# A change to a kernel

A Trainium2 kernel in Tile. Each change is traced through the code before it is run; then its result is given, and at the end why.

## The inputs

From the reference program:

~~~python
D_MODEL = 1024
BATCH = 1
SEQ = 512
DEPTH = 2
GRID_W = 64
CTX_LEN = 256
EPS = 1e-6
N_MOD = 6
HEAD_DIM = 64
N_Q_HEADS = D_MODEL // 128
N_KV_HEADS = N_Q_HEADS // 4
Q_GROUP = N_Q_HEADS // N_KV_HEADS
Q_W = N_Q_HEADS * HEAD_DIM
KV_W = N_KV_HEADS * HEAD_DIM
Q_BLOCK = 128
ROPE_THETA = 10000.0
ROPE_AXIS_DIM = HEAD_DIM // 2
ROPE_FREQS = ROPE_AXIS_DIM // 2
GMLP_CHUNK = 128
GMLP_GROUPS = 4
GMLP_WIDTH = D_MODEL // 2
GMLP_GROUP_W = GMLP_WIDTH // GMLP_GROUPS
GLA_HEADS = 4
GLA_QK_W = D_MODEL // 4
GLA_V_W = D_MODEL // 2
GLA_DK = GLA_QK_W // GLA_HEADS
GLA_DV = GLA_V_W // GLA_HEADS
GLA_RANK = 16
GLA_TAU = 16.0
GLA_CHUNK = 64
FFN_HIDDEN = 128 * ((8 * D_MODEL // 3 + 127) // 128)
CONV_WIDTH = 3
IN_SPLITS = (GMLP_WIDTH, GMLP_WIDTH, Q_W, KV_W, KV_W, GLA_QK_W, GLA_QK_W, GLA_V_W, GLA_RANK, GLA_RANK, GLA_V_W, D_MODEL, D_MODEL, D_MODEL)
IN_WIDTH = sum(IN_SPLITS)
kernel_name = "hybrid_gated_branch_diffusion_block"
~~~

The reference program's inputs, by name, type and shape:

~~~text
x: float32 [1, 512, 1024]
c: float32 [1, 1024]
ctx: float32 [1, 256, 1024]
c_ctx: float32 [1024]
w_ada: float32 [2, 1024, 6144]
b_ada: float32 [2, 6144]
norm1_g: float32 [2, 1024]
norm2_g: float32 [2, 1024]
w_in: float32 [2, 1024, 6432]
q_norm_g: float32 [2, 64]
k_norm_g: float32 [2, 64]
gmlp_norm_g: float32 [2, 512]
w_spatial: float32 [2, 4, 128, 128]
b_spatial: float32 [2, 4, 128]
w_alpha2: float32 [2, 2, 16, 256]
b_alpha: float32 [2, 2, 256]
gla_norm_g: float32 [2, 512]
w_br_a: float32 [2, 512, 1024]
w_br_b: float32 [2, 512, 1024]
w_br_c: float32 [2, 512, 1024]
w_out: float32 [2, 1024, 1024]
w_ffn_up: float32 [2, 1024, 5632]
conv_w: float32 [2, 3, 5632]
conv_b: float32 [2, 5632]
w_ffn_down: float32 [2, 2816, 1024]
final_norm_g: float32 [1024]
~~~

## The kernel

This version passes the check below. Parts that the changes do not touch are left out, as marked.

~~~python
import math
from contextlib import ExitStack
import numpy as np
import concourse.bass as bass
import concourse.tile as tile
from concourse import mybir
from concourse._compat import with_exitstack
F32 = mybir.dt.float32
F32R = mybir.dt.float32r
I32 = mybir.dt.int32
AF = mybir.ActivationFunctionType
ALU = mybir.AluOpType
PSUM = bass.MemoryType.PSUM
P = 128
D = 1024
KT = 8
TX = 512
TC = 256
TA = TX + TC
# ... lines 20 to 26 left out
C_N1, C_N2, C_BADA, C_QG, C_QGP, C_KG, C_KGP, C_GMG, C_BAL, C_GLG, C_CW, C_CB = (
    0, 8, 16, 64, 65, 66, 67, 68, 72, 76, 80, 80 + 132)
C_LAYER = 80 + 132 + 44
# ... lines 30 to 32 left out
NCV = C_EPS + 2
FB_W = (416, 384, 384)
@with_exitstack
def hybrid_kernel(ctx: ExitStack, tc: tile.TileContext, A: dict, out: bass.AP):
    nc = tc.nc
    V, S, G, TE = nc.vector, nc.scalar, nc.gpsimd, nc.tensor
    cnt = [0]
    ph = ["init"]
    def opened(name, bufs=1, **kw):
        cm = tc.tile_pool(name=name, bufs=bufs, **kw)
        return cm, cm.__enter__()
    def close(cm):
        cm.__exit__(None, None, None)
    def T(pl, shape, tag, dt=F32, bufs=None):
        cnt[0] += 1
        return pl.tile(shape, dt, tag=tag, name=f"{ph[0]}__{tag}_{cnt[0]}", **({} if bufs is None else {"bufs": bufs}))
    cp = ctx.enter_context(tc.tile_pool(name="const", bufs=1))
    wp = ctx.enter_context(tc.tile_pool(name="w", bufs=1))
    tp = ctx.enter_context(tc.tile_pool(name="tmp", bufs=1))
    hp = ctx.enter_context(tc.tile_pool(name="h", bufs=1))
    def tmp(w=TA, dt=F32):
        return T(tp, [P, w], "t", dt, bufs=4)
    def ftmp(w=TA, dt=F32):
        return T(tp, [P, w], "f", dt, bufs=2)
    cv = T(cp, [P, NCV], "cv")
    G.dma_start(out=cv, in_=A["cvec"])
    ident = T(cp, [P, P], "ident")
    G.dma_start(out=ident, in_=A["ident"])
    ones = T(cp, [P, 3, P], "ones")
    G.dma_start(out=ones, in_=A["ones"])
    mods = [T(cp, [P, 48, 2], f"mods{l}") for l in range(2)]
    amod = T(cp, [P, 8, 2], "amod")
    def wload(src, n=D):
        raw = T(wp, [P, D], "wr", bufs=3)
        nc.sync.dma_start(out=raw[:, :n], in_=src)
        return raw
    def make_cond(pl):
        cond = T(pl, [P, 2, D], "cond")
        G.dma_start(out=cond[:, 0, :], in_=A["c_row"].partition_broadcast(P))
        G.dma_start(out=cond[:, 1, :], in_=A["cc_row"].partition_broadcast(P))
        for i in range(2):
            for a in (0, 512):
                th = tmp()
                S.activation(th[:, :512], cond[:, i, a:a + 512], AF.Tanh, scale=0.5)
                V.scalar_tensor_tensor(cond[:, i, a:a + 512], th[:, :512], 1.0, cond[:, i, a:a + 512], ALU.add, ALU.mult)
        V.tensor_scalar(out=cond, in0=cond, scalar1=0.5, scalar2=None, op0=ALU.mult)
        return cond
    def ada(pl, cond, l, chunks, nb):
        for ch in chunks:
            for kt in range(KT):
                old, ph[0] = ph[0], f"ada{l}"
                j = ch * 8 + kt
                w = T(pl, [P, D], "wa", bufs=nb)
                nc.sync.dma_start(out=w, in_=A["w_ada"][l, j])
                for i in range(2):
                    junk = T(pl, [P, D], "junk", dt=mybir.dt.bfloat16, bufs=1)
                    V.scalar_tensor_tensor(junk, w, 1.0, cond[:, i, :], ALU.mult, ALU.mult,
                                           accum_out=mods[l][:, j, i:i + 1])
                if kt == KT - 1:
                    ada_bias(l, ch)
                ph[0] = old
                yield
    def ada_bias(l, ch):
        c0 = l * C_LAYER + C_BADA + ch * 8
        m = mods[l][:, ch * 8:ch * 8 + 8, :]
        V.tensor_tensor(out=m, in0=m, in1=cv[:, c0:c0 + 8].unsqueeze(2).to_broadcast([P, 8, 2]), op=ALU.add)
    def drain(gen, n=None):
        while n is None or n > 0:
            if next(gen, "end") == "end":
                return
            if n is not None:
                n -= 1
    def ranges(W):
        return [(0, 0, TX)] if W == TX else [(0, 0, TX), (1, TX, TA)]
    def colmm(ps, lhsT, rhs, W):
        for _, a, b in ranges(W):
            TE.matmul(out=ps[:, a:b], lhsT=lhsT, rhs=rhs[:, a:b], start=True, stop=True)
    def rstd_of(ps, n):
        y0 = tmp()
        S.activation(y0[:, :n], ps, AF.Abs_reciprocal_sqrt, bias=cv[:, C_EPS:C_EPS + 1])
        y2 = tmp()
        S.activation(y2[:, :n], y0[:, :n], AF.Square, scale=RS2)
# ... lines 115 to 134 stand in the diff
    def set_amod(l, gcol, scale_ch):
# ... lines 136 to 156 stand in the diff
    def wsplit(raw, n):
        wh = T(wp, [P, 512], "wh", F32R, bufs=3)
# ... lines 159 to 183 stand in the diff
        S.activation(t, t, AF.Tanh, scale=GELU_C * GELU_A)
        V.scalar_tensor_tensor(dst, t, 1.0, ps, ALU.add, ALU.mult)
# ... lines 186 to 192 stand in the diff
    for k in range(KT):
        t = T(xin, [P, TA], "xin", bufs=8)
        nc.sync.dma_start(out=t, in_=A["xc"][:, k, :])
        xs.append(t)
    condT = T(xin, [P, 2, KT, 2], "condT")
    G.dma_start(out=condT[:, 0], in_=A["condT"])
    S.activation(condT[:, 1], condT[:, 0], AF.Tanh, scale=0.5)
# ... lines 200 to 208 stand in the diff
        w = wload(A["w_ada0"][:, k, :])
# ... lines 210 to 215 stand in the diff
    for k in range(KT):
        TE.transpose(pst[:, 2 * k:2 * k + 2], shr[:, k * P:(k + 1) * P], ident[0:2, 0:2])
# ... lines 218 to 236 stand in the diff
        atok = [T(gvp, [P, 32], "atok", bufs=6) for _ in range(6)]
        al_cm, alp = opened("al%d" % l, side="right")
        wsp = T(alp, [P, 4, P], "wsp")
        G.dma_start(out=wsp, in_=A["wsp"][l])
        bsp = T(alp, [P, 4, P], "bsp")
        G.dma_start(out=bsp, in_=A["bsp"][l])
        v2 = [T(alp, [P, 512], "v2", bufs=6) for _ in range(ntx)]
        ssv = T(alp, [P, 24], "ssv")
        def v_part(ps, c0, n, tok, o0):
            t = tmp()
            gelu2(v2[tok][:, o0:o0 + n], ps[:, c0:c0 + n], t[:, :n])
            for g in range(n // P):
                j = ftmp()
                gg = o0 // P + g
# ... lines 251 to 271 stand in the diff
                    S.copy(out=atok[tk], in_=ps[:, 256:288])
                    v4 = vst[tk].rearrange("p (a b) -> p a b", b=64)
                    src = ps[:, 128:256].rearrange("p (a b) -> p a b", b=64)
                    split(v4[:, 0:4:3, :], v4[:, 1:3, :], src)
                    S.copy(out=gv[tk][:, 0:P], in_=ps[:, 288:416])
# ... lines 277 to 283 stand in the diff
        if l == 0:
            drain(ada0)
# ... lines 286 to 291 stand in the diff
        yc_h, yc_l = [], []
        gla_cm, gp = opened("gla%d" % l)
        a1T = T(gp, [32, TA], "a1T")
        w2 = T(gp, [32, 4, P], "w2")
        G.dma_start(out=w2, in_=A["w2"][l])
        amask = T(gp, [P, 2, P], "amask", I32)
        G.dma_start(out=amask, in_=A["amask"])
        smask = T(gp, [P, TA], "smask", mybir.dt.bfloat16)
        G.memset(smask, 1.0)
        G.memset(smask[:, ::64], 0.0)
        at = T(psb, [P, 1024], "big")
        for tk in range(6):
            TE.transpose(at[0:32, tk * P:(tk + 1) * P], atok[tk], ident)
        S.copy(out=a1T, in_=at[0:32, :TA])
        def gla_decay(pair):
            ep, em, dcs = [], [], []
            for hd in (2 * pair, 2 * pair + 1):
                pz = T(psb, [P, 1024], "big")
                colmm(pz, w2[:, hd, :], a1T, TA)
                ba = cv[:, lc + C_BAL + hd:lc + C_BAL + hd + 1]
                e_ = T(gp, [P, TA], "E+", bufs=3)
                z_ = T(gp, [P, TA], "E-", bufs=3)
                S.activation(e_, pz[:, :TA], AF.Abs, bias=ba)
                V.tensor_scalar(out=z_, in0=pz[:, :TA], scalar1=ba, scalar2=0.0, op0=ALU.add, op1=ALU.min)
                S.activation(e_, e_, AF.Exp, scale=-1.0)
                ep.append(e_)
                em.append(z_)
            for z_, e_ in zip(em, ep):
                S.activation(e_, e_, AF.Ln, bias=1.0)
            for z_, e_ in zip(em, ep):
                V.tensor_tensor(out=z_, in0=z_, in1=e_, op=ALU.subtract)
                V.tensor_tensor_scan(z_[0:64], smask[0:64], z_[0:64], 0.0, ALU.mult, ALU.add)
                V.tensor_tensor_scan(z_[64:128, ::-1], smask[64:128], z_[64:128, ::-1], 0.0, ALU.mult, ALU.add)
                S.activation(e_, z_, AF.Exp, scale=1.0 / 16)
                S.activation(z_, z_, AF.Exp, scale=-1.0 / 16)
# ... lines 327 to 332 left out
        first = gla_decay(0)
        ph[0] = f"L{l}gmlp"
# ... lines 335 to 337 left out
        V.tensor_scalar(out=ssv[:, :n4], in0=ssv[:, :n4], scalar1=1.0 / P, scalar2=4 * EPS, op0=ALU.mult, op1=ALU.add)
        S.activation(rv[:, :n4], ssv[:, :n4], AF.Abs_reciprocal_sqrt)
        S.activation(rw[:, :n4], rv[:, :n4], AF.Square, scale=RS2)
        V.tensor_tensor(out=rw[:, :n4], in0=rw[:, :n4], in1=ssv[:, :n4], op=ALU.mult)
        V.scalar_tensor_tensor(rv[:, :n4], rw[:, :n4], 1.5, rv[:, :n4], ALU.subtract, ALU.mult, reverse0=True)
        for tk in range(ntx):
            V.tensor_tensor(out=v2[tk].rearrange("p (g c) -> p g c", c=P), in0=v2[tk].rearrange("p (g c) -> p g c", c=P),
                            in1=rv[:, tk * 4:tk * 4 + 4].unsqueeze(2).to_broadcast([P, 4, P]), op=ALU.mult)
        ya_h, ya_l = [], []
        def gmlp_u(g):
            pu = mtile(psb, wload(A["w_u"][l, g]), KT, hh, hl, W)
            u2 = tmp()
            t = tmp()
            gelu2(u2[:, :W], pu[:, :W], t[:, :W])
            return u2
        def gmlp_f(g, u2):
            pf = T(psb, [P, 1024], "big")
            for tk in range(ntx):
                TE.matmul(out=pf[:, tk * P:(tk + 1) * P], lhsT=v2[tk][:, g * P:(g + 1) * P], rhs=wsp[:, g, :],
                          start=True, stop=True)
            f = ftmp()
            V.scalar_tensor_tensor(f[:, :W].rearrange("p (n i) -> p n i", i=P), pf[:, :W].rearrange("p (n i) -> p n i", i=P),
                                   cv[:, lc + C_GMG + g:lc + C_GMG + g + 1],
                                   bsp[:, g, :].unsqueeze(1).to_broadcast([P, ntx, P]), ALU.mult, ALU.add)
            V.scalar_tensor_tensor(f[:, :W], f[:, :W], 0.5, u2[:, :W], ALU.mult, ALU.mult)
            hi, lo = ytile()
            split(hi, lo, f[:, :W])
            ya_h.append(hi)
            ya_l.append(lo)
        prev = None
        for g in range(4):
            u2 = gmlp_u(g)
            if prev is not None:
                gmlp_f(g - 1, prev)
            prev = u2
        gmlp_f(3, prev)
        close(al_cm)
# ... lines 375 to 381 stand in the diff
                yield
                old, ph[0] = ph[0], f"L{l}{name}"
                if m % 2 == 0:
                    raw = wload(A["w_br"][l, gate * 4 + m // 2])
                py = mtile(psb, raw[:, (m % 2) * 512:(m % 2 + 1) * 512], 4, yh, yl, W)
# ... lines 387 to 396 stand in the diff
                    S.activation(hi, th[:, :W], AF.Identity, scale=0.5)
                    V.scalar_tensor_tensor(lo, th[:, :W], 0.5, hi.bitcast(F32), ALU.mult, ALU.subtract)
                    mo[1].append(hi)
                    mo[2].append(lo)
                ph[0] = old
                yield
        fill = merge("mga", 0, 0, ya_h, ya_l)
        ph[0] = f"L{l}gla"
        gb_cm, gb = opened("glb%d" % l, side="right")
        zb = []
        for i in range(2):
            z = T(gb, [P, 4, P], f"zb{i}")
            G.memset(z, 0.0)
            zb.append(z)
        def gla_pair(pair, dk):
            ep, em, dcs = dk
            pq = mtile(psb, wload(A["w_gq"][l, pair]), KT, hh, hl, W)
            qin, kin = ep, em
            for i in range(2):
                for d in range(2):
                    q_ = ep[i][d * 64:d * 64 + 64, :W]
                    V.scalar_tensor_tensor(q_, pq[i * 64:i * 64 + 64, :W], 0.125, q_, ALU.mult, ALU.mult)
            pk = mtile(psb, wload(A["w_gk"][l, pair]), KT, hh, hl, TA)
            kst = []
            for i in range(2):
                for d in range(2):
                    k_ = em[i][d * 64:d * 64 + 64]
                    V.tensor_tensor(out=k_, in0=pk[i * 64:i * 64 + 64, :TA], in1=k_, op=ALU.mult)
                ks = tmp()
# ... lines 426 to 428 left out
                kst.append(ks)
            yield
            kt_, sl, am_ = [], [], [[], []]
            def attend(i):
                for t0, t1 in ((0, 4), (4, 6))[:len(ranges(W))]:
                    n_ = t1 - t0
# ... lines 435 to 446 left out
            for i in range(2):
                pt = T(psb, [P, 1024], "big")
# ... lines 449 to 459 left out
            def useg(i, cs_):
                ho = (2 * pair + i) * P
                pu = []
# ... lines 463 to 470 left out
            def step(i, pu, c0, r0, c, cn):
                n_ = (c - c0) // 2
                V.scalar_tensor_tensor(sl[i][r0:r0 + 64, cn, :], sl[i][r0:r0 + 64, c, :], dcs[i][r0:r0 + 64, c:c + 1],
                                       pu[c % 2][r0:r0 + 64, n_ * P:(n_ + 1) * P], ALU.mult, ALU.add)
            def ctx_states(i):
                pu = useg(i, [8, 9, 10, 11])
# ... lines 477 to 479 left out
            def x_states(i):
                pu = useg(i, list(range(8)))
# ... lines 482 to 484 left out
            def outp(i):
# ... lines 486 to 495 left out
                sq = tmp()
                S.activation(sq[:, :W], po[:, :W], AF.Square)
                o_s = qin[i]
                V.tensor_scalar(out=o_s[:, :W], in0=po[:, :W], scalar1=cv[:, lc + C_GLG + hd:lc + C_GLG + hd + 1],
                                scalar2=None, op0=ALU.mult)
                return sq
            def onorm(i, sq):
                p2 = T(psb, [P, 1024], "big")
                colmm(p2, ones[:, 2, :], sq, W)
                r = rstd_of(p2[:, :W], W)
                V.tensor_tensor(out=qin[i][:, :W], in0=qin[i][:, :W], in1=r[:, :W], op=ALU.mult)
            def ogate(i):
                hd = 2 * pair + i
                pr = mtile(psb, wload(A["w_r"][l, hd]), KT, hh, hl, W)
                o_s, th = qin[i], kin[i]
                S.activation(th[:, :W], pr[:, :W], AF.Tanh, scale=0.5)
                V.scalar_tensor_tensor(th[:, :W], th[:, :W], 1.0, pr[:, :W], ALU.add, ALU.mult)
                V.scalar_tensor_tensor(o_s[:, :W], o_s[:, :W], 0.5, th[:, :W], ALU.mult, ALU.mult)
                hi, lo = ytile()
                split(hi, lo, o_s[:, :W])
                yc_h.append(hi)
                yc_l.append(lo)
            ctx_states(0)
            yield
            attend(1)
            x_states(0)
            yield
            ctx_states(1)
            yield
            sq0 = outp(0)
            x_states(1)
            yield
            onorm(0, sq0)
            sq1 = outp(1)
            ogate(0)
            onorm(1, sq1)
            ogate(1)
# ... lines 533 to 599 stand in the diff
            t, i, qt = u
            r0, q0 = i * 64, qt * P
            kr = keys(qt)
            c0 = kr[0][0]
            qs = qst[t, i]
            ps = T(psb, [P, 1024], "big")
# ... lines 606 to 646 stand in the diff
            if i == 1 and qt == ntx - 1:
                hi, lo = ytile()
# ... lines 649 to 682 stand in the diff
                drain(ada0, 1)
# ... lines 684 to 725 stand in the diff
            for _, a, b in ranges(W):
                V.scalar_tensor_tensor(ac[:, a + 1:b], pu[:, a:b - 1], cwt[0], ac[:, a + 1:b], ALU.mult, ALU.add)
# ... lines 728 to 734 stand in the diff
            V.scalar_tensor_tensor(th[:, :W], th[:, :W], 1.0, g_, ALU.add, ALU.mult)
            V.scalar_tensor_tensor(th[:, :W], th[:, :W], 0.5, v_, ALU.mult, ALU.mult)
            hi = T(fp, [P, W], "act", F32R, bufs=18)
            lo = T(fp, [P, W], "act", F32R, bufs=18)
# ... lines 739 to 746 stand in the diff
                if j not in acts:
                    up(j)
            if g1 < NH:
                up(g1)
            ah = [acts[j][0] for j in range(g0, g1)]
# ... lines 752 to 763 stand in the diff
                    o_ = tmp()
                    V.scalar_tensor_tensor(o_[:, :b - a], xm[k][:, a:b], cv[:, C_FNG + k:C_FNG + k + 1], r[:, :b - a],
                                           ALU.mult, ALU.mult)
                    nc.sync.dma_start(out=out[:, k, a:b], in_=o_[:, :b - a])
            for n_, part in enumerate([[rg] for rg in rgs] if last else [ranges(W)]):
                for m in range(KT):
                    raw = wload(A["w_dn"][l, m, :, g0 * P:g1 * P], (g1 - g0) * P)
# ... lines 771 to 791 stand in the diff
    L, K, M = w.shape
    return np.ascontiguousarray(
        w.reshape(L, K // P, P, M // P, P).transpose(0, 3, 2, 1, 4).reshape(L, M // P, P, K))
def _pc(v):
    return v.reshape(-1, P).T
def _layout(I):
    I = {k: np.asarray(v) for k, v in I.items()}
    L = 2
    f32 = np.float32
    A = {}
    xc = np.concatenate([I["x"][0], I["ctx"][0]], axis=0)
    A["xc"] = np.ascontiguousarray(xc.T.reshape(KT, P, TA).transpose(1, 0, 2))
# ... lines 804 to 806 left out
    A["w_ada0"] = np.ascontiguousarray(wa[0, :, :D].reshape(KT, P, D).transpose(1, 0, 2))
    cT = np.stack([I["c"].reshape(D), I["c_ctx"].reshape(D)], axis=1)
    A["condT"] = np.ascontiguousarray(cT.reshape(KT, P, 2).transpose(1, 0, 2))
    A["w_ada"] = np.ascontiguousarray(wa.transpose(0, 2, 1).reshape(L, 48, P, D))
    w = I["w_in"]
    o = np.cumsum([0, 512, 512, 512, 128, 128, 256, 256, 512, 16, 16, 512, 1024, 1024, 1024])
    u, v, q, k, vv, gq, gk, gv, af, ab, r, ga, gb, gc = [w[:, :, o[i]:o[i + 1]] for i in range(14)]
    groups = [np.concatenate([v[:, :, 384:], vv, af, ab, gv[:, :, :128]], axis=2), gv[:, :, 128:], v[:, :, :384]]
    for i, g in enumerate(groups):
        n = g.shape[2]
        A["w_fb%d" % i] = np.ascontiguousarray(g.reshape(L, KT, P, n).transpose(0, 2, 1, 3).reshape(L, P, KT * n))
    A["w_u"], A["w_k"], A["w_gq"], A["w_gk"], A["w_r"] = _mt(u), _mt(k)[:, 0], _mt(gq), _mt(gk), _mt(r)
    A["w_k"] = np.ascontiguousarray(A["w_k"])
    perm = np.concatenate([np.concatenate([np.arange(t * 64, t * 64 + 64), np.arange((t + 4) * 64, (t + 4) * 64 + 64)])
                           for t in range(4)])
    A["w_q"] = _mt(q[:, :, perm])
    A["w_g"] = np.concatenate([_mt(ga), _mt(gb), _mt(gc)], axis=1)
# ... lines 824 to 841 left out
    for l in range(L):
# ... lines 843 to 846 left out
        cols.append(_pc(I["gmlp_norm_g"][l]))
        ba = I["b_alpha"][l].reshape(2, 4, 64)
        cols.append(np.concatenate([ba[0].T, ba[1].T], axis=0))
        cols.append(_pc(I["gla_norm_g"][l]))
        for t in range(3):
            cols.append(_pc(I["conv_w"][l, t]))
        cols.append(_pc(I["conv_b"][l]))
    cols.append(_pc(I["final_norm_g"]))
    cols += [np.full((P, 1), EPS, f32), np.full((P, 1), 4 * EPS, f32)]
    A["cvec"] = np.ascontiguousarray(np.concatenate(cols, axis=1).astype(f32, copy=False))
    A["ident"] = np.eye(P, dtype=f32)
# ... lines 858 to 861 left out
    t = np.arange(TX)
    inv = (f32(10000.0) ** (-np.arange(16, dtype=f32) / f32(16))).astype(f32)
    d = np.arange(64)
    pos = np.where((d < 32)[:, None], (t // 64)[None], (t % 64)[None]).astype(f32)
    ang = (pos * inv[d % 16][:, None]).astype(f32)
    sgn = np.where(d % 32 < 16, f32(-1), f32(1))[:, None]
    A["cs"] = np.ascontiguousarray(np.stack([np.tile(np.cos(ang), (2, 1)), np.tile(np.sin(ang) * sgn, (2, 1))],
                                            axis=1).astype(f32))
    j = np.arange(P)[:, None]
    i = np.arange(P)[None]
    same = (j // 64) == (i // 64)
    A["amask"] = np.ascontiguousarray(np.stack([same & (j <= i), same & (j >= i)], axis=1).astype(np.int32))
    return A
def kernel(**inputs):
# ... lines 876 to 882 stand in the diff
    A["spill"] = nc.dram_tensor("spill", (KT, P, TA), F32, kind="Internal").ap()
    A["xsp"] = nc.dram_tensor("xsp", (KT, P, TX), F32, kind="Internal").ap()
    o = nc.dram_tensor("outT", (P, KT, TX), F32, kind="ExternalOutput").ap()
    with tile.TileContext(nc) as tc:
        with tc.manual_schedule(engines={mybir.EngineType.PE}):
            hybrid_kernel(tc, A, o)
    r = _run(nc, [arrays], core_ids=[0])
    y = r.results[0]["outT"]
    return np.ascontiguousarray(y.transpose(2, 1, 0).reshape(1, TX, D))
~~~

## The check

Each version is built for the chip and then run in the instruction-level simulator with its race detector on. The run must end, and the outputs must be finite and agree with the reference within bounds. A version can fail by a data race, a semaphore race, a deadlock, NaN or inf, wrong values, a read of memory that it has not written, or a refusal by the build. The simulator fills memory that was never written with NaN and refuses most reads of bytes that still belong to an earlier tile. Tile gives a tile its slot at its first write; tiles of one tag take their slots in the order in which the code first writes them, while other ready work may be reordered; a deadlock over slots is found when the kernel is built. The race detector takes semaphore waits and drains, with what follows from them, as order. Queue order serves between TensorE's matmuls and transposes, except in the row-tile case below; on another engine it does not order a compute instruction's write after an earlier compute instruction's read, whatever the distance. It also counts as data races, when nothing orders them, two engines on one PSUM bank and 32-partition quadrant, reads included; two matmuls from different row tiles of one tiling mode into one bank and quadrant; and two Pool instructions in which different Q7 cores both read or both write the same 16 partitions, the cores being counted from each operand's start partition. A wait on an engine's compute instruction covers its earlier compute instructions. Most reads of SBUF or PSUM bytes last written under another tensor's name are refused, padding included.

## Change 1, to the kernel above

~~~diff
--- before.py
+++ after.py
@@ -115,20 +115,18 @@
         V.scalar_tensor_tensor(y2[:, :n], ps, EPS, y2[:, :n], ALU.add, ALU.mult)
         V.scalar_tensor_tensor(y0[:, :n], y2[:, :n], 1.5, y0[:, :n], ALU.subtract, ALU.mult, reverse0=True)
         return y0
-    def sumsq(xs, a, b, psb, tag):
-        n = b - a
-        ss = T(tp, [P, TX], "ss", bufs=2)
-        for k in range(KT):
-            if k == 0:
-                S.activation(ss[:, :n], xs[k][:, a:b], AF.Square)
-            else:
-                sq = tmp()
-                S.activation(sq[:, :n], xs[k][:, a:b], AF.Square)
-                V.tensor_tensor(out=ss[:, :n], in0=ss[:, :n], in1=sq[:, :n], op=ALU.add)
-        yield
+    def acc_sq(ss, k, x):
+        n = x.shape[-1]
+        if k == 0:
+            S.activation(ss[:, :n], x, AF.Square)
+        else:
+            sq = tmp()
+            S.activation(sq[:, :n], x, AF.Square)
+            V.tensor_tensor(out=ss[:, :n], in0=ss[:, :n], in1=sq[:, :n], op=ALU.add)
+    def norm_r(ss, n, psb, tag):
         ps = T(psb, [P, 512], tag)
         TE.matmul(out=ps[:, :n], lhsT=ones[:, 0, :], rhs=ss[:, :n], start=True, stop=True)
-        yield rstd_of(ps[:, :n], n)
+        return rstd_of(ps[:, :n], n)
     def htiles():
         return ([T(hp, [P, TA], "hh", F32R, bufs=8) for _ in range(KT)],
                 [T(hp, [P, TA], "hl", F32R, bufs=8) for _ in range(KT)])
@@ -136,21 +134,15 @@
         c = l * C_LAYER + gcol
         V.scalar_tensor_tensor(amod, mods[l][:, scale_ch * 8:scale_ch * 8 + 8, :], 1.0,
                                cv[:, c:c + 8].unsqueeze(2).to_broadcast([P, 8, 2]), ALU.add, ALU.mult)
-    def modulated(l, xs, rg, shift_ch, h, psb, tag):
+    def h_tile(l, x, k, rg, r, shift_ch, h):
         i, a, b = rg
         n = b - a
-        g = sumsq(xs, a, b, psb, tag)
-        next(g)
-        yield
-        r = next(g)
-        for k in range(KT):
-            t = tmp()
-            sh = mods[l][:, shift_ch * 8 + k, i:i + 1]
-            hi, lo = h[0][k][:, a:b], h[1][k][:, a:b]
-            V.scalar_tensor_tensor(t[:, :n], xs[k][:, a:b], amod[:, k, i:i + 1], r[:, :n], ALU.mult, ALU.mult)
-            S.activation(hi, t[:, :n], AF.Identity, bias=sh)
-            V.scalar_tensor_tensor(lo, t[:, :n], sh, hi.bitcast(F32), ALU.add, ALU.subtract)
-        yield
+        t = tmp()
+        sh = mods[l][:, shift_ch * 8 + k, i:i + 1]
+        hi, lo = h[0][k][:, a:b], h[1][k][:, a:b]
+        V.scalar_tensor_tensor(t[:, :n], x[:, a:b], amod[:, k, i:i + 1], r[:, :n], ALU.mult, ALU.mult)
+        S.activation(hi, t[:, :n], AF.Identity, bias=sh)
+        V.scalar_tensor_tensor(lo, t[:, :n], sh, hi.bitcast(F32), ALU.add, ALU.subtract)
     def split(hi, lo, src):
         S.copy(out=hi, in_=src)
         V.tensor_tensor(out=lo, in0=src, in1=hi.bitcast(F32), op=ALU.subtract)
@@ -159,25 +151,34 @@
         wl = T(wp, [P, 512], "wl", F32R, bufs=3)
         split(wh[:, :n], wl[:, :n], raw)
         return wh, wl
-    def mtile(psb, raw, K, hi, lo, rg, apart=False):
+    def wsplits(raw, K):
+        return [wsplit(raw[:, k0 * P:min(k0 + 4, K) * P], min(4, K - k0) * P) for k0 in range(0, K, 4)]
+    def mm3(ps, w, k, K, hi, lo, rg):
+        c = (k % 4) * P
+        a_h, a_l = w[k // 4][0][:, c:c + P], w[k // 4][1][:, c:c + P]
+        f, e = (k == 0), (k == K - 1)
+        for _, a, b in rg:
+            TE.matmul(out=ps[:, a:b], lhsT=a_h, rhs=hi[k][:, a:b], start=f, stop=False)
+            TE.matmul(out=ps[:, a:b], lhsT=a_h, rhs=lo[k][:, a:b], start=False, stop=False)
+        for _, a, b in rg:
+            TE.matmul(out=ps[:, a:b], lhsT=a_l, rhs=hi[k][:, a:b], start=False, stop=e)
+    def mtile_g(psb, raw, K, hi, lo, rg):
         ps = T(psb, [P, 1024], "big")
         if isinstance(rg, int):
             rg = ranges(rg)
-        w = []
-        for k0 in range(0, K, 4):
-            n = min(4, K - k0)
-            w.append(wsplit(raw[:, k0 * P:(k0 + n) * P], n * P))
-        for grp in ([[r] for r in rg] if apart else [rg]):
-            for k in range(K):
-                c = (k % 4) * P
-                a_h, a_l = w[k // 4][0][:, c:c + P], w[k // 4][1][:, c:c + P]
-                f, e = (k == 0), (k == K - 1)
-                for _, a, b in grp:
-                    TE.matmul(out=ps[:, a:b], lhsT=a_h, rhs=hi[k][:, a:b], start=f, stop=False)
-                    TE.matmul(out=ps[:, a:b], lhsT=a_h, rhs=lo[k][:, a:b], start=False, stop=False)
-                for _, a, b in grp:
-                    TE.matmul(out=ps[:, a:b], lhsT=a_l, rhs=hi[k][:, a:b], start=False, stop=e)
+        w = wsplits(raw, K)
+        for k in range(K):
+            mm3(ps, w, k, K, hi, lo, rg)
+            if k % 4 == 3 and k < K - 1:
+                yield
         return ps
+    def mtile(*a):
+        g = mtile_g(*a)
+        while True:
+            try:
+                next(g)
+            except StopIteration as e:
+                return e.value
     def gelu2(dst, ps, t):
         S.activation(t, ps, AF.Square)
         V.scalar_tensor_tensor(t, t, 1.0 / GELU_A, ps, ALU.add, ALU.mult)
@@ -186,7 +187,7 @@
     spill, xsp = A["spill"], A["xsp"]
     ph[0] = "start"
     cond_cm, condp = opened("cond0")
-    x_cm, xin = opened("xin", side="right")
+    x_cm, xin = opened("xin")
     psn_cm, psn = opened("psn", bufs=1, space=PSUM)
     cond = make_cond(condp)
     xs = []
@@ -200,9 +201,12 @@
     V.scalar_tensor_tensor(condT[:, 0], condT[:, 1], 1.0, condT[:, 0], ALU.add, ALU.mult)
     V.tensor_scalar(out=condT[:, 0], in0=condT[:, 0], scalar1=0.5, scalar2=None, op0=ALU.mult)
     h = htiles()
-    nrm = [modulated(0, xs, rg, 0, h, psn, f"n{rg[0]}") for rg in ranges(TA)]
-    for g in nrm:
-        next(g)
+    sss = []
+    for _, a, b in ranges(TA):
+        ss = T(xin, [P, TX], "ss", bufs=2)
+        for k in range(KT):
+            acc_sq(ss, k, xs[k][:, a:b])
+        sss.append(ss)
     ada0 = ada(condp, cond, 0, (1, 2, 4), 3)
     psh = T(psn, [P, 1024], "psh")
     for k in range(KT):
@@ -210,6 +214,7 @@
         for a in (0, 512):
             TE.matmul(out=psh[0:2, a:a + 512], lhsT=condT[:, 0, k, :], rhs=w[:, a:a + 512], start=(k == 0), stop=(k == 7))
         drain(ada0, 1)
+    rr = [norm_r(sss[i], b - a, psn, f"n{i}") for i, a, b in ranges(TA)]
     shr = T(xin, [2, D], "shr")
     S.copy(out=shr, in_=psh[0:2, :])
     pst = T(psn, [P, 512], "pst")
@@ -218,19 +223,19 @@
     S.copy(out=mods[0][:, 0:8, :], in_=pst[:, 0:16].rearrange("p (k c) -> p k c", c=2))
     ada_bias(0, 0)
     set_amod(0, C_N1, 1)
-    for g in nrm:
-        drain(g)
+    xres = xs
     close(psn_cm)
-    close(x_cm)
     for l in range(2):
         W = TA if l == 0 else TX
         ntx = 6 if l == 0 else 4
         lc = l * C_LAYER
         hh, hl = h
         ph[0] = f"L{l}fb"
-        yp_cm, yp = opened("y%d" % l, side="right")
-        vst = [T(yp, [P, 256], "vst", F32R, bufs=6) for _ in range(6)]
-        qgs = T(yp, [P, 2], "qgs")
+        def h_next(k, rg):
+            h_tile(l, xres[k], k, rg, rr[rg[0]], 0, h)
+        vs_cm, vsp = opened("vst%d" % l, side="right")
+        vst = [T(vsp, [P, 256], "vst", F32R, bufs=6) for _ in range(6)]
+        qgs = T(vsp, [P, 2], "qgs")
         V.tensor_scalar(out=qgs, in0=cv[:, lc + C_QG:lc + C_QG + 2], scalar1=0.125, scalar2=None, op0=ALU.mult)
         gv_cm, gvp = opened("gv%d" % l, side="right")
         gv = [T(gvp, [P, 512], "gv", bufs=6) for _ in range(6)]
@@ -251,21 +256,30 @@
                 S.activation(j[:, :P], v2[tok][:, o0 + g * P:o0 + (g + 1) * P], AF.Square,
                              accum_out=ssv[:, tok * 4 + gg:tok * 4 + gg + 1])
         psf_cm, psf = opened("psf%d" % l, bufs=8, space=PSUM)
-        for gi in ((0, 1, 2) if l == 0 else (2, 0, 1)):
+        for gi in (2, 0, 1):
             n = FB_W[gi]
             toks = range(ntx if gi == 2 else 6)
             pss = [T(psf, [P, 512], "fb") for _ in toks]
             for k in range(KT):
                 if k % 2 == 0:
                     raw = wload(A["w_fb%d" % gi][l, :, k * n:(k + 2) * n], 2 * n)
+                if gi == 2:
+                    for rg in ranges(W):
+                        h_next(k, rg)
+                elif gi == 0 and l == 1:
+                    h_next(k, (1, TX, TA))
                 wh, wl = wsplit(raw[:, (k % 2) * n:(k % 2 + 1) * n], n)
+                if gi == 2 and l == 1 and k == 4:
+                    rr.append(norm_r(sss[1], TC, psf, "fb"))
                 for tk in toks:
                     a, b = tk * P, (tk + 1) * P
                     TE.matmul(out=pss[tk][:, :n], lhsT=hh[k][:, a:b], rhs=wh[:, :n], start=(k == 0), stop=False)
                     TE.matmul(out=pss[tk][:, :n], lhsT=hh[k][:, a:b], rhs=wl[:, :n], start=False, stop=False)
                     TE.matmul(out=pss[tk][:, :n], lhsT=hl[k][:, a:b], rhs=wh[:, :n], start=False, stop=(k == 7))
-                if l == 0:
+                if l == 0 and gi < 2:
                     drain(ada0, 1)
+            if gi == 2 and l == 0 or gi == 0 and l == 1:
+                close(x_cm)
             for tk in toks:
                 ps = pss[tk]
                 if gi == 0:
@@ -277,7 +291,10 @@
                     if tk < ntx:
                         v_part(ps, 0, P, tk, 384)
                 elif gi == 1:
-                    S.copy(out=gv[tk][:, P:512], in_=ps[:, :384])
+                    if tk % 2:
+                        S.copy(out=gv[tk][:, P:512], in_=ps[:, :384])
+                    else:
+                        V.tensor_copy(out=gv[tk][:, P:512], in_=ps[:, :384])
                 else:
                     v_part(ps, 0, 384, tk, 0)
         close(psf_cm)
@@ -286,6 +303,7 @@
             close(cond_cm)
         psb_cm, psb = opened("psb%d" % l, bufs=3, space=PSUM)
         psm_cm, psm = opened("psm%d" % l, bufs=2, space=PSUM)
+        yp_cm, yp = opened("y%d" % l)
         def ytile():
             return T(yp, [P, W], "y", F32R, bufs=12), T(yp, [P, W], "y", F32R, bufs=12)
         ph[0] = f"L{l}gla"
@@ -375,7 +393,8 @@
         def merge(name, step, gate, yh, yl, mo=None):
             for m in range(8):
                 old, ph[0] = ph[0], f"L{l}{name}"
-                pg = mtile(psb, wload(A["w_g"][l, gate * 8 + m]), KT, hh, hl, W)
+                pg = yield from mtile_g(psb, wload(A["w_g"][l, gate * 8 + m]), KT, hh, hl, W)
+                ph[0] = f"L{l}{name}"
                 th = ftmp()
                 S.activation(th[:, :W], pg[:, :W], AF.Tanh, scale=0.5)
                 ph[0] = old
@@ -387,10 +406,10 @@
                 V.scalar_tensor_tensor(th[:, :W], th[:, :W], 1.0, py[:, :W], ALU.add, ALU.mult)
                 if step > 0:
                     pv = T(mo[0], [P, W], "pv", bufs=1)
-                    G.dma_start(out=pv[:, :W], in_=spill[m, :, :W])
+                    nc.sync.dma_start(out=pv[:, :W], in_=spill[m, :, :W])
                     V.tensor_tensor(out=th[:, :W], in0=th[:, :W], in1=pv[:, :W], op=ALU.add)
                 if step < 2:
-                    G.dma_start(out=spill[m, :, :W], in_=th[:, :W])
+                    nc.sync.dma_start(out=spill[m, :, :W], in_=th[:, :W])
                 else:
                     hi = T(mo[0], [P, W], "m", F32R, bufs=16)
                     lo = T(mo[0], [P, W], "m", F32R, bufs=16)
@@ -533,67 +552,75 @@
         for pair in range(2):
             dk = first if pair == 0 else gla_decay(1)
             if pair == 1:
-                drain(fill, 1)
+                drain(fill, 2)
             for _ in gla_pair(pair, dk):
-                drain(fill, 1)
+                drain(fill, 2)
         drain(fill)
         close(gla_cm)
         close(gb_cm)
         close(gv_cm)
         ph[0] = f"L{l}att"
         yb_h, yb_l = [], []
-        close(psm_cm)
-        psm_cm, psm = opened("psv%d" % l, bufs=1, space=PSUM)
         att_cm, ap = opened("att%d" % l)
-        cs = T(ap, [P, 2, TX], "cs")
-        G.dma_start(out=cs, in_=A["cs"])
-        def qk_norm_rope(ps, W_, g, gp_):
+        pre_cm, pp = opened("attp%d" % l)
+        cs = T(pp, [P, 2, TX], "cs")
+        nc.sync.dma_start(out=cs, in_=A["cs"])
+        def qk_rope(ps, W_, g, gp_):
             sq = tmp()
             S.activation(sq[:, :W_], ps[:, :W_], AF.Square)
             sh = tmp()
             V.stream_shuffle(sh[:, :TX], ps[:, :TX], SWAP)
-            qn = T(ap, [P, TA], "qn", bufs=1)
+            qn = T(pp, [P, TA], "qn", bufs=2)
             V.scalar_tensor_tensor(qn[:, :TX], ps[:, :TX], g, cs[:, 0, :], ALU.mult, ALU.mult)
             if W_ > TX:
                 V.tensor_scalar(out=qn[:, TX:W_], in0=ps[:, TX:W_], scalar1=g, scalar2=None, op0=ALU.mult)
             V.scalar_tensor_tensor(sh[:, :TX], sh[:, :TX], gp_, cs[:, 1, :], ALU.mult, ALU.mult)
             V.tensor_tensor(out=qn[:, :TX], in0=qn[:, :TX], in1=sh[:, :TX], op=ALU.add)
-            yield
+            return qn, sq
+        def qk_norm(qn, sq, W_):
             p2 = T(psb, [P, 1024], "big")
             colmm(p2, ones[:, 1, :], sq, W_)
             r = rstd_of(p2[:, :W_], W_)
             V.tensor_tensor(out=qn[:, :W_], in0=qn[:, :W_], in1=r[:, :W_], op=ALU.mult)
-            yield qn
-        fill = merge("mgc", 1, 2, yc_h, yc_l, (ap,))
-        pk = mtile(psb, wload(A["w_k"][l]), KT, hh, hl, TA)
-        gk_ = qk_norm_rope(pk, TA, cv[:, lc + C_KG:lc + C_KG + 1], cv[:, lc + C_KGP:lc + C_KGP + 1])
-        next(gk_)
-        pq = mtile(psb, wload(A["w_q"][l, 0]), KT, hh, hl, W)
-        gq_ = qk_norm_rope(pq, W, qgs[:, 0:1], qgs[:, 1:2])
-        next(gq_)
-        kn = next(gk_)
-        khh = []
+        khh = [T(ap, [P, TA], f"khh{i}", F32R) for i in range(2)]
         kl = T(ap, [P, TA], "kl", F32R)
-        for i in range(2):
-            kk = T(ap, [P, TA], f"khh{i}", F32R)
-            for d in range(2):
-                S.copy(out=kk[d * 64:d * 64 + 64], in_=kn[i * 64:i * 64 + 64])
-            khh.append(kk)
-            V.tensor_tensor(out=kl[i * 64:i * 64 + 64], in0=kn[i * 64:i * 64 + 64],
-                            in1=kk[i * 64:i * 64 + 64].bitcast(F32), op=ALU.subtract)
-        drain(fill, 1)
-        qnext = next(gq_)
-        drain(fill, 1)
-        units = [(t, i, qt) for t in range(4) for i in range(2) for qt in range(ntx)]
-        qst, ys, prs, pts = {}, {}, {}, {}
+        qst = {}
+        def kstack(kn):
+            for i in range(2):
+                kk, r = khh[i], slice(i * 64, i * 64 + 64)
+                for d in range(2):
+                    S.copy(out=kk[d * 64:d * 64 + 64], in_=kn[r])
+                V.tensor_tensor(out=kl[r], in0=kn[r], in1=kk[r].bitcast(F32), op=ALU.subtract)
         def qstack(t, qn):
             for i in range(2):
-                qs = T(ap, [P, W], "qs", F32R, bufs=3)
+                qs = T(ap, [P, W], "qs", F32R, bufs=8)
                 r0, r1 = i * 64, 64 - i * 64
                 S.copy(out=qs[r0:r0 + 64], in_=qn[r0:r0 + 64, :W])
                 V.tensor_tensor(out=qs[r1:r1 + 64], in0=qn[r0:r0 + 64, :W], in1=qs[r0:r0 + 64].bitcast(F32),
                                 op=ALU.subtract)
                 qst[t, i] = qs
+        fill = merge("mgc", 1, 2, yc_h, yc_l, (ap,))
+        pend = None
+        for t in range(-1, 4):
+            if t < 0:
+                ps = mtile(psb, wload(A["w_k"][l]), KT, hh, hl, TA)
+                now = qk_rope(ps, TA, cv[:, lc + C_KG:lc + C_KG + 1], cv[:, lc + C_KGP:lc + C_KGP + 1])
+            else:
+                ps = mtile(psb, wload(A["w_q"][l, t]), KT, hh, hl, W)
+                now = qk_rope(ps, W, qgs[:, 0:1], qgs[:, 1:2])
+            if pend is not None:
+                qk_norm(pend[0], pend[1], TA if t == 0 else W)
+                if t == 0:
+                    kstack(pend[0])
+                else:
+                    qstack(t - 1, pend[0])
+            pend = now
+        qk_norm(pend[0], pend[1], W)
+        qstack(3, pend[0])
+        close(pre_cm)
+        run_cm, rp = opened("attr%d" % l)
+        units = [(t, i, qt) for t in range(4) for i in range(2) for qt in range(ntx)]
+        ys, prs, pts = {}, {}, {}
         def keys(qt):
             return [(0, TX), (TX, TA)] if qt < 4 else [(TX, TA)]
         def scores(u):
@@ -606,41 +633,42 @@
             for a, b in kr:
                 TE.matmul(out=ps[:, a:b], lhsT=qs[:, q0:q0 + P], rhs=khh[i][:, a:b], start=True, stop=False)
                 TE.matmul(out=ps[:, a:b], lhsT=qs[r0:r0 + 64, q0:q0 + P], rhs=kl[r0:r0 + 64, a:b], start=False, stop=True)
-            st = T(ap, [P, 4], "st", bufs=6)
+            st = T(rp, [P, 4], "st", bufs=4)
             V.reduce_max(out=st[:, 0:1], in_=ps[:, c0:TA], axis=mybir.AxisListType.X, negate=True)
-            pr = T(ap, [P, TA], "pr", bufs=3)
+            pr = T(rp, [P, TA], "pr", bufs=2)
             S.activation(pr[:, c0:TA], ps[:, c0:TA], AF.Exp, bias=st[:, 0:1], accum_out=st[:, 1:2])
             V.reciprocal(out=st[:, 2:3], in_=st[:, 1:2])
             V.tensor_scalar(out=pr[:, c0:TA], in0=pr[:, c0:TA], scalar1=st[:, 2:3], scalar2=None, op0=ALU.mult)
             prs[u] = pr
         def turn(u):
             t, i, qt = u
-            c0 = keys(qt)[0][0]
-            k0, qq = c0 // P, qt % 2
+            k0, qq = keys(qt)[0][0] // P, qt % 2
             if qq == 0:
-                pts[t, i, qt // 2] = (T(ap, [P, 6, 256], "pt", F32R, bufs=4), T(ap, [P, 6, 256], "pt", F32R, bufs=4))
+                pts[t, i, qt // 2] = (T(rp, [P, 6, 256], "pt", F32R, bufs=4), T(rp, [P, 6, 256], "pt", F32R, bufs=4))
             pth, ptl = pts[t, i, qt // 2]
             pr = prs.pop(u)
-            pt = T(psb, [P, 1024], "big")
-            for kt in range(k0, 6):
-                TE.transpose(pt[:, kt * P:(kt + 1) * P], pr[:, kt * P:(kt + 1) * P], ident)
-            src = pt[:, c0:TA].rearrange("p (k q) -> p k q", q=P)
-            split(pth[:, k0:6, qq * P:(qq + 1) * P], ptl[:, k0:6, qq * P:(qq + 1) * P], src)
+            for ka in range(k0, 6, 3) if k0 == 0 else (k0,):
+                kb = min(ka + 3, 6)
+                pt = T(psm, [P, 512], "sm")
+                for kt in range(ka, kb):
+                    TE.transpose(pt[:, (kt - ka) * P:(kt - ka + 1) * P], pr[:, kt * P:(kt + 1) * P], ident)
+                src = pt[:, :(kb - ka) * P].rearrange("p (k q) -> p k q", q=P)
+                split(pth[:, ka:kb, qq * P:(qq + 1) * P], ptl[:, ka:kb, qq * P:(qq + 1) * P], src)
         def weigh(u):
             t, i, qt = u
             qh = qt // 2
             k0 = keys(qt)[0][0] // P
             r0, r1 = i * 64, 64 - i * 64
             pth, ptl = pts.pop((t, i, qh))
-            pv = T(psm, [P, 512], "sv", bufs=2)
+            pv = T(psm, [P, 512], "sm")
             for kt in range(k0, 6):
                 vv = vst[kt][:, i * P:(i + 1) * P]
                 TE.matmul(out=pv[:, :256], lhsT=vv, rhs=pth[:, kt, :], start=(kt == k0), stop=False)
                 TE.matmul(out=pv[:, :256], lhsT=vv, rhs=ptl[:, kt, :], start=False, stop=(kt == 5))
-            if (t, 0) not in ys:
-                ys[t, 0] = T(ap, [P, W], "yraw", bufs=1)
-            y = ys[t, 0]
-            yo = T(ap, [P, 256], "yo", bufs=1)
+            if t not in ys:
+                ys[t] = T(rp, [P, W], "yraw", bufs=2)
+            y = ys[t]
+            yo = T(rp, [P, 256], "yo", bufs=1)
             S.copy(out=yo[r0:r0 + 64], in_=pv[r1:r1 + 64, :256])
             V.tensor_tensor(out=y[r0:r0 + 64, qh * 256:qh * 256 + 256], in0=pv[r0:r0 + 64, :256],
                             in1=yo[r0:r0 + 64], op=ALU.add)
@@ -649,34 +677,31 @@
                 split(hi, lo, y)
                 yb_h.append(hi)
                 yb_l.append(lo)
-        qstack(0, qnext)
         nu = len(units)
-        gq_ = None
+        due = 0.0
         for s in range(nu + 4):
             if s < nu:
-                t, i, qt = units[s]
-                if i == 1 and qt == 0 and t < 3:
-                    pq = mtile(psb, wload(A["w_q"][l, t + 1]), KT, hh, hl, W)
-                    gq_ = qk_norm_rope(pq, W, qgs[:, 0:1], qgs[:, 1:2])
-                    next(gq_)
-                if i == 1 and qt == 2 and t < 3:
-                    qstack(t + 1, next(gq_))
                 scores(units[s])
             if 0 <= s - 2 < nu:
                 turn(units[s - 2])
-            if s % 2 == 1 and s < nu:
-                drain(fill, 1)
+            if s < nu and units[s][2] < 4:
+                due += 0.75
+                while due >= 1.0:
+                    drain(fill, 1)
+                    due -= 1.0
             if 0 <= s - 4 < nu and units[s - 4][2] % 2 == 1:
                 weigh(units[s - 4])
         drain(fill)
+        close(run_cm)
         close(att_cm)
+        close(vs_cm)
         if l == 0:
-            cond_cm, condp = opened("cond1")
+            cond_cm, condp = opened("cond1", side="right")
             cond = make_cond(condp)
-            ada0 = ada(condp, cond, 0, (3, 5), 1)
-            ada1 = ada(condp, cond, 1, (1, 0, 2, 4, 3, 5), 1)
+            ada0 = ada(condp, cond, 0, (3, 5), 2)
+            ada1 = ada(condp, cond, 1, (1, 0, 2, 4, 3, 5), 2)
         ph[0] = f"L{l}mgb"
-        mp_cm, mp = opened("m%d" % l)
+        mp_cm, mp = opened("m%d" % l, side="right")
         mh, ml = [], []
         for _ in merge("mgb", 2, 1, yb_h, yb_l, (mp, mh, ml)):
             if l == 0:
@@ -684,42 +709,44 @@
         if l == 0:
             drain(ada0)
         close(yp_cm)
-        close(psm_cm)
-        psm_cm, psm = opened("pso%d" % l, bufs=2, space=PSUM)
         ph[0] = f"L{l}wo"
-        x_cm, xpool = opened("x%d" % l, side="right")
+        x_cm, xpool = opened("x%d" % l)
         xm = [T(xpool, [P, W], "x", bufs=8) for _ in range(KT)]
         rgs = ranges(TA) if l == 0 else [(0, 0, 256), (0, 256, 512)]
         set_amod(l, C_N2, 4)
         h = htiles()
-        nrm = [modulated(l, xm, rg, 3, h, psm, "sm") for rg in rgs]
         def resid(m, ps, rg, gate_ch, x0):
             i, a, b = rg
             V.scalar_tensor_tensor(xm[m][:, a:b], ps[:, a:b], mods[l][:, gate_ch * 8 + m, i:i + 1], x0, ALU.mult, ALU.add)
+        sss = [T(xpool, [P, TX], "ss", bufs=2) for _ in rgs]
         for n_, rg in enumerate(rgs):
+            i, a, b = rg
             for m in range(KT):
-                i, a, b = rg
                 ps = mtile(psb, wload(A["w_o"][l, m]), KT, mh, ml, [rg])
                 x0 = ftmp()
-                G.dma_start(out=x0[:, a:b], in_=A["xc"][:, m, a:b] if l == 0 else xsp[m, :, a:b])
+                nc.sync.dma_start(out=x0[:, a:b], in_=A["xc"][:, m, a:b] if l == 0 else xsp[m, :, a:b])
                 resid(m, ps, rg, 2, x0[:, a:b])
-                if n_ == 1 and m == 3:
-                    next(nrm[0])
-                    next(nrm[0])
-                if l == 0:
-                    drain(ada1, 1)
+                acc_sq(sss[n_], m, xm[m][:, a:b])
+                if n_ == 1 and m == 1:
+                    rr = [norm_r(sss[0], rgs[0][2] - rgs[0][1], psm, "sm")]
         close(mp_cm)
-        next(nrm[1])
         ph[0] = f"L{l}ffn"
-        ff_cm, fp = opened("ffn%d" % l)
+        ff_cm, fp = opened("ffn%d" % l, side="right")
         acts = {}
-        def up_half(j, half, mid=None):
+        def up_half(j, half, first=False):
             jj = half * NH + j
             raw = wload(A["w_up"][l, jj])
-            if mid is None:
+            if not first:
                 pu = mtile(psb, raw, KT, h[0], h[1], W)
             else:
-                pu = mtile(psb, raw, KT, h[0], h[1], rgs, apart=True)
+                pu = T(psb, [P, 1024], "big")
+                w = wsplits(raw, KT)
+                for n_, rg in enumerate(rgs):
+                    for k in range(KT):
+                        h_tile(l, xm[k], k, rg, rr[n_], 3, h)
+                        if n_ == 0 and k == 4:
+                            rr.append(norm_r(sss[1], rgs[1][2] - rgs[1][1], psm, "sm"))
+                        mm3(pu, w, k, KT, h[0], h[1], [rg])
             ac = T(fp, [P, W], "ac", bufs=4)
             cwt = [cv[:, lc + C_CW + tap * 44 + jj:lc + C_CW + tap * 44 + jj + 1] for tap in range(3)]
             S.activation(ac, pu[:, :W], AF.Identity, bias=cv[:, lc + C_CB + jj:lc + C_CB + jj + 1], scale=cwt[1])
@@ -728,7 +755,7 @@
                 V.scalar_tensor_tensor(ac[:, a:b - 1], pu[:, a + 1:b], cwt[2], ac[:, a:b - 1], ALU.mult, ALU.add)
             return ac
         def up(j):
-            g_ = up_half(j, 0, True if j == 0 else None)
+            g_ = up_half(j, 0, j == 0)
             v_ = up_half(j, 1)
             th = ftmp()
             S.activation(th[:, :W], g_, AF.Tanh, scale=0.5)
@@ -739,8 +766,7 @@
             split(hi, lo, th[:, :W])
             acts[j] = (hi, lo)
             if l == 0:
-                drain(ada1, 2)
-        next(nrm[1])
+                drain(ada1, 1)
         groups = [(0, 8), (8, 16), (16, 22)]
         for gi, (g0, g1) in enumerate(groups):
             for j in range(g0, g1):
@@ -752,12 +778,9 @@
             al = [acts[j][1] for j in range(g0, g1)]
             last = g1 == NH
             if last and l == 0:
-                h = htiles()
-                nrm = [modulated(1, xm, rg, 0, h, psm, "sm") for rg in rgs]
                 drain(ada1)
-                set_amod(1, C_N1, 1)
-            elif last:
-                nrm = [sumsq(xm, a, b, psm, "sm") for _, a, b in rgs]
+            if last:
+                sss = [T(xpool, [P, TX], "ss", bufs=2) for _ in rgs]
             def final(rg, r):
                 _, a, b = rg
                 for k in range(KT):
@@ -771,21 +794,31 @@
                     ps = mtile(psb, raw, g1 - g0, ah, al, part)
                     for rg in part:
                         resid(m, ps, rg, 5, xm[m][:, rg[1]:rg[2]])
-                    if last and l == 0 and n_ == 0:
-                        G.dma_start(out=xsp[m], in_=xm[m][:, :TX])
-                    if last and n_ == 1 and m == 3:
-                        next(nrm[0])
-                        r = next(nrm[0])
+                    if l == 0 and not last:
+                        drain(ada1, 2)
+                    if not last:
+                        continue
+                    _, a, b = part[0]
+                    acc_sq(sss[n_], m, xm[m][:, a:b])
+                    if l == 0 and n_ == 0:
+                        nc.sync.dma_start(out=xsp[m], in_=xm[m][:, :TX])
+                    if n_ == 1 and m == 2:
+                        rr = [norm_r(sss[0], rgs[0][2] - rgs[0][1], psm, "sm")]
                         if l == 1:
-                            final(rgs[0], r)
-        next(nrm[1])
-        r = next(nrm[1])
+                            final(rgs[0], rr[0])
+        if l == 0:
+            h = htiles()
+            set_amod(1, C_N1, 1)
+            xres = xm
+        else:
+            rr.append(norm_r(sss[1], 256, psm, "sm"))
         if l == 1:
-            final(rgs[1], r)
+            final(rgs[1], rr[1])
         close(ff_cm)
         if l == 0:
             close(cond_cm)
-        close(x_cm)
+        if l == 1:
+            close(x_cm)
         close(psm_cm)
         close(psb_cm)
 def _mt(w):
@@ -876,7 +909,7 @@
     import concourse.bacc as _bacc
     from concourse.bass_utils import run_bass_kernel_spmd as _run
     arrays = _layout(inputs)
-    nc = _bacc.Bacc("TRN2", target_bir_lowering=False, num_devices=1)
+    nc = _bacc.Bacc("TRN2", target_bir_lowering=False, num_devices=1, dynamic_dma_scratch_size=8192)
     A = {}
     for n, a in arrays.items():
         A[n] = nc.dram_tensor(n, a.shape, mybir.dt.from_np(a.dtype), kind="ExternalInput").ap()
~~~

### Trace

1. The diff, in order.
- `sumsq`/`modulated` become `acc_sq`, `norm_r` and `h_tile`. Tag "ss" leaves `tp`; each r is a "t" tile (bufs=4).
- `mtile` is split into `wsplits`, `mm3` and `mtile_g`, which yields once after k=3 when K=8.
- `xin` moves to the left side and stays open into the fb phase. The h tiles are made inside the gi==2 loop (and gi==0 for l=1).
- "vst" gets its own right pool, and the y pool moves left.
- `merge` uses `yield from`; spill DMAs move to sync; drain counts change.
- Attention: q/k work is hoisted into `attp`, "qs" has 8 buffers, "pr" 2, "st" 4, "yraw" 2, and transposes go through "sm" in `psm`.
- wo/ffn: `x` left, `m`/`ffn`/`cond1` right; squares accumulate per m; h is made in the first `up_half`.
- `dynamic_dma_scratch_size=8192`.

2. Pool nesting. At the start the left side holds cond0, xin; psn closes alone in PSUM. In l=0 the right side gains vst, gv, al. After gi==2, `close(x_cm)` pops the left top; later `close(cond_cm)` pops cond0. Then y and gla open left; al closes before glb opens right; gla, glb, gv close in order. att, attp open, attp closes, attr opens, attr and att close, then vst. cond1 and m0 open right, y0 closes left, x0 opens left, m0 closes, ffn0 opens and closes, cond1 closes. x0 alone stays on the left and is closed after gi==0 of l=1, before y1 opens. PSUM closes psm then psb. Every close takes the top of its side.

3. Who writes `rr` and h before they are read? For l=0, `rr` has two entries before `h_next`. At fb l=0, each k runs `h_next` for both ranges before its matmuls. For l=1, `rr` holds one entry from n_==1, m==2 of the last down group. gi==2 uses range (0,0,512) and toks 0..3, columns up to 512 only. `rr.append(...)` comes at k==4, and gi==0 calls `h_next(k, (1, TX, TA))` before toks 4,5 read columns 512..767. gi==1 comes later. `sss[1]` and `xres` lie in x0, closed only after gi==0. All reads are covered.

4. Can the held r tiles starve tag "t" (4 slots)? At the start two `norm_r` calls need y0, y2 twice, four at most. In fb two r and one t are live. At l=1, k==4: rr[0], y0, y2, and a t already consumed by `lo`. Then `v_part` takes one t beside rr[1]. In the first `up_half` the count is the same. In attention new sq, new sh and y0 take three at most; y2 has the fourth, since the pending sq's last reader is the `colmm` whose result y0 reads. No cycle.

5. `amod` and `mods`. The eight startup drains finish chunk 1 before `set_amod(0, C_N1, 1)`. gi 0 and 1 give 16 drains for chunks 2 and 4. Chunks 3 and 5 are drained during mgb. `drain(ada1)` precedes `set_amod(1, C_N1, 1)`, and that follows the last layer-0 `h_tile`.

6. `mtile_g` held across a yield: PSUM and weight slots. The held pg takes one of 3 "big" tiles and its second wh/wl pair takes one of 3 each. A foreign `mtile` needs two wh and two wl: 1+2=3. With pg held, `outp` and `onorm` need one big each. `useg`'s allocations are left out; its `pu[c % 2]` suggests two tiles, which still makes 3 if they are "big". PE keeps written order, so the rest of pg follows. The accumulation halves sit in different banks from foreign tiles, so no foreign start clears their bits. The returned ps arrives through `StopIteration.value` or `yield from`. This closes as far as printed lines show.

7. Two ranges in one bank for l=1: `rgs` is 0:256 and 256:512 of `pu`. The n_ loop is outer, so range 0 finishes k=7 before range 1's start=True. The Trainium skill's PSUM page says that start clears bits and not data, so range 0's finished sums stay. `norm_r` at k==4 writes an "sm" bank, not pu's.

8. "pr" with 2 buffers. At s=2, `scores` makes pr(2) while pr(0), pr(1) are live, and `turn(0)` is written afterwards. Does this lock? PE runs scores(2) matmuls, which need only a big slot and qs/khh/kl, then transposes(0), which need pr(0) and an "sm" slot. Exp(2) waits for pr(0)'s release by those transposes. ScalarE is not manually ordered, so the `split` copies of turn(0) may go ahead of Exp(2). ps(2) stays held meanwhile, plus a possible pg: at most two or three bigs, and nothing before transposes(0) in PE order needs Exp(2). "st" has 4 slots for about three live. It costs time only.

9. `turn` indices: k0=0 gives ka=0,3 with kb=3,6; k0=4 gives ka=4, kb=6, 256 columns. Source and destination are both [P, kb-ka, 128]. "pt" pairs: s=2 makes qh0, s=4 makes qh1, s=5 weighs qh0, s=6 needs qh2: 4 slots suffice. `weigh` takes "sm" after the copies of earlier ones. PSUM is 3*2+2=8 banks; psf is 8 alone; psn is 2+1+1+1=5.

10. SBUF, attention l=0, in bytes. Constants: cv about 2112, ident 512, ones 1536, mods 768, amod 64 = 4992. wp 12288+12288=24576. tp 12288+6144=18432. hp 49152. Base 97152. y 36864; vst 6176; att: khh and kl 9216, qs 24576, pv 3072 = 36864; attr: st 128, pr 6144, pt 24576, yraw 6144, yo 1024 = 38016. Sum 215072 against 229376-8192, about 221,000. The gap is about 6,000, so it fits.

11. Is the halved scratch enough? The remaining Pool DMAs are row loads into 128 partitions and the two broadcasts; the repeated spill, xsp and cs traffic moves to sync. The Trainium skill's DMA page puts the SWDGE rings in this carveout but gives no count that 8 KiB would break. The builder's handling stays an uncertainty.

12. DRAM order. spill and xsp are written and read through tracked `dma_start` calls on sync; same-queue order would not be enough, but Tile puts completion semaphores on the dependency. m's step-1 read precedes its step-1 write through th. xsp is written in l=0 after resid of range 0 and holds all columns :TX, since rgs[0] there is 0:512.

13. Sums of squares. `acc_sq` overwrites at k==0; `norm_r` for sss[0] comes after range 0's eight m; sss[1] is read only after n_=1 ends. `final(rgs[0])` reads columns 0:256, finished; final(rgs[1]) comes after all. `gv` copies by VectorE from PSUM are fp32 and legal. Attention drains: 32 units*0.75=24 steps, 8 m*3, with a full drain after.

14. Weighing: no fault was found. The riskiest access is pr(s) on two slots, closed by PE reaching `TE.transpose(... pr ...)` of turn(s-2) without needing Exp(s). Residual doubt lies in the left-out `useg` allocations, the SBUF margin of about 6 KB and the smaller DMA scratch. The forecast is a pass.

Verdict before the run: it passes the check (chance of passing: 82 in 100).

### Result

The version passed the check.

## Why change 1 passed

A near version deadlocked:

~~~text
DeadlockException: Deadlock detected!
Tile L0att__y_1007_5528 (needed by I-5530, InstTensorCopy from kernel.py::147) is waiting for a slot of tag 'y' of pool 'y0' (bufs=12); all of that tag's slots are held by L0att__y_795_4470, L0att__y_796_4471, L0att__y_901_4999, L0att__y_902_5000, L0gla__y_460_2380, L0gla__y_461_2381, L0gla__y_471_2456, L0gla__y_472_2457, L0gla__y_576_3260, L0gla__y_577_3261, L0gla__y_587_3336, L0gla__y_588_3337.
Tile L0att__yraw_1022_5589 (needed by I-5592, InstTensorTensor from kernel.py::673) is waiting for a slot of tag 'yraw' of pool 'attr0' (bufs=1); all of that tag's slots are held by L0att__yraw_916_5060.
[cut]
~~~

From that version to this one:

~~~diff
--- before.py
+++ after.py
@@ -667,5 +667,5 @@
                 TE.matmul(out=pv[:, :256], lhsT=vv, rhs=ptl[:, kt, :], start=False, stop=(kt == 5))
             if t not in ys:
-                ys[t] = T(rp, [P, W], "yraw", bufs=1)
+                ys[t] = T(rp, [P, W], "yraw", bufs=2)
             y = ys[t]
             yo = T(rp, [P, 256], "yo", bufs=1)
@@ -910,5 +910,5 @@
     from concourse.bass_utils import run_bass_kernel_spmd as _run
     arrays = _layout(inputs)
-    nc = _bacc.Bacc("TRN2", target_bir_lowering=False, num_devices=1)
+    nc = _bacc.Bacc("TRN2", target_bir_lowering=False, num_devices=1, dynamic_dma_scratch_size=8192)
     A = {}
     for n, a in arrays.items():
~~~

The tight place is tag `y`, with 12 slots. In layer 0 the eight `L0gla__y` tiles are operands of `mgc` until the branch matmuls of its m=7. `yb` of t=0 and t=1 take the other four. Hi of t=2, `L0att__y_1007_5528`, is therefore needed at s=39, by the `weigh` of unit 35. Each m costs three fill steps, so the matmuls of m=7 belong to the 24th. With `due += 0.75` only where `qt < 4`, 21 steps are done by s=39 and the 24th comes at s=45.

With `yraw` at `bufs=1`, t=3's tile (`L0att__yraw_1022_5589`, needed at s=41) waits for `L0att__yraw_916_5060`, which the t=2 split still reads. The `pv` tiles of s=41 and s=43 then likely hold both `sm` slots. TensorE, kept in written order, stops at the transposes of s=44, before m=7; the cut message does not name that link.

`"yraw", bufs=2` lets t=3 proceed: `pv` is freed, TensorE reaches s=45 and the `y` slots come back. The rule is the stated one: slots go at first write, in written order within a tag.

The second buffer costs 3072 bytes. Trace totals give 215072, above about 212,800 with 16 KiB of scratch and below about 221,000 with 8 KiB, so `dynamic_dma_scratch_size=8192` likely pays for it (that pairing not run).

The trace in hindsight. The forecast was right. It rested on no fault being found in steps 2 to 13; the place that nearly broke was not examined. Step 9 checked "pt" and "sm", and step 13 counted 24 fill steps, but neither set them against the 12 `y` slots or the `yraw` reuse.

Step 14 is false: "The riskiest access is pr(s) on two slots". It is `yraw` with `y`, as the near run shows.

Step 11 is false: "The remaining Pool DMAs are row loads into 128 partitions and the two broadcasts". `w2` is `[32, 4, P]`, so it covers 32 partitions.

Step 6 guessed at the left-out `useg` allocations, step 10 took cv as about 2112 bytes, and step 11 left the scratch open. The pass settles that slots, space and scratch suffice for the build and the simulator, not the chip.

To carry over. When interleaved work frees a shared tag's slots, count the iteration at which its last reader is written against the one at which the next tile is needed, and check that buffers between them, such as `yraw`, let in-order TensorE reach that reader.
